# A change to a kernel

A Trainium2 kernel in Tile. Each change is traced through the code before it is run; then its result is given, and at the end why.

## The inputs

From the reference program:

~~~python
D_MODEL = 1024
BATCH = 1
SEQ = 2048
DEPTH = 1
CHUNK = 64
MIX_WIDTH = D_MODEL
HG_WIDTH = MIX_WIDTH // 2
HG_HEAD_DIM = 128
HG_HEADS = HG_WIDTH // HG_HEAD_DIM
S5_WIDTH = MIX_WIDTH - HG_WIDTH
S5_GROUP = 16
S5_GROUPS = S5_WIDTH // S5_GROUP
S5_STATE = 64
IN_WIDTH = 4 * HG_WIDTH + S5_WIDTH
D_FF = ((8 * D_MODEL // 3) + 127) // 128 * 128
CONV_WIDTH = 3
EPS = 1e-6
DT_MIN = 1e-3
DT_MAX = 1e-1
kernel_name = "hgrn2_s5_parallel_hybrid_block"
_drawn_inputs = setup_inputs
def setup_inputs(seed: int = 0) -> dict:
    key = jax.random.key(seed)
    ks = jax.random.split(key, 24)
    f32 = jnp.float32
    def nrm(k, shape, s):
        return jax.random.normal(k, shape, f32) * s
    def gain(k, shape):
        return 1.0 + 0.02 * jax.random.normal(k, shape, f32)
    a_im = jnp.broadcast_to(jnp.pi * jnp.arange(S5_STATE, dtype=f32), (DEPTH, S5_GROUPS, S5_STATE))
    return {
        "x": nrm(ks[0], (BATCH, SEQ, D_MODEL), 1.0),
        "in_norm_g": gain(ks[1], (DEPTH, D_MODEL)),
        "w_in": nrm(ks[2], (DEPTH, D_MODEL, IN_WIDTH), D_MODEL ** -0.5),
        "hg_lb": nrm(ks[3], (DEPTH + 1, HG_WIDTH), 0.1),
        "hg_norm_g": gain(ks[4], (DEPTH, HG_WIDTH)),
        "s5_a_re": -0.5 * jnp.exp(nrm(ks[5], (DEPTH, S5_GROUPS, S5_STATE), 0.02)),
        "s5_a_im": jnp.array(a_im),
        "s5_log_dt": jax.random.uniform(ks[6], (DEPTH, S5_GROUPS), f32, math.log(DT_MIN), math.log(DT_MAX)),
        "s5_b_re": nrm(ks[7], (DEPTH, S5_GROUPS, S5_STATE, S5_GROUP), (2 * S5_GROUP) ** -0.5),
        "s5_b_im": nrm(ks[8], (DEPTH, S5_GROUPS, S5_STATE, S5_GROUP), (2 * S5_GROUP) ** -0.5),
        "s5_c_re": nrm(ks[9], (DEPTH, S5_GROUPS, S5_GROUP, S5_STATE), S5_STATE ** -0.5),
        "s5_c_im": nrm(ks[10], (DEPTH, S5_GROUPS, S5_GROUP, S5_STATE), S5_STATE ** -0.5),
        "s5_d": nrm(ks[11], (DEPTH, S5_WIDTH), 1.0),
        "s5_w_glu": nrm(ks[12], (DEPTH, S5_WIDTH, S5_WIDTH), S5_WIDTH ** -0.5),
        "s5_b_glu": nrm(ks[13], (DEPTH, S5_WIDTH), 0.01),
        "w_out": nrm(ks[14], (DEPTH, MIX_WIDTH, D_MODEL), MIX_WIDTH ** -0.5),
        "ffn_norm_g": gain(ks[15], (DEPTH, D_MODEL)),
        "w_up": nrm(ks[16], (DEPTH, D_MODEL, 2 * D_FF), D_MODEL ** -0.5),
        "conv_w": nrm(ks[17], (DEPTH, CONV_WIDTH, 2 * D_FF), CONV_WIDTH ** -0.5),
        "conv_b": nrm(ks[18], (DEPTH, 2 * D_FF), 0.01),
        "w_down": nrm(ks[19], (DEPTH, D_FF, D_MODEL), D_FF ** -0.5),
        "final_norm_g": gain(ks[20], (D_MODEL,)),
    }
def setup_inputs(seed=0):
    import zlib
    import numpy as np
    out = dict(_drawn_inputs(seed))
    spreads = {}
    factors = {'in_norm_g': 2.828,
     'hg_norm_g': 6.844,
     's5_a_re': 8.0,
     's5_b_re': 3.457,
     's5_b_im': 3.448,
     's5_c_re': 3.442,
     's5_c_im': 3.46,
     's5_b_glu': 8.0,
     'ffn_norm_g': 4.178,
     'conv_b': 8.0,
     'final_norm_g': 2.953}
    for name, (base, spread) in spreads.items():
        noise = np.random.default_rng([zlib.crc32(name.encode()), seed]).standard_normal(out[name].shape)
        drawn = base * np.exp(spread * noise) if base else spread * noise
        out[name] = __import__('jax').numpy.asarray(drawn.astype(out[name].dtype))
    for name, factor in factors.items():
        out[name] = (out[name] * factor).astype(out[name].dtype)
    return out
~~~

## The kernel

This version passes the check below. Parts that the changes do not touch are left out, as marked.

~~~python
import math
from collections import defaultdict
from contextlib import ExitStack
import numpy as np
import concourse.bass as bass
from concourse import mybir
F32 = mybir.dt.float32
F32R = mybir.dt.float32r
I32 = mybir.dt.int32
AF = mybir.ActivationFunctionType
ALU = mybir.AluOpType
PSUM = bass.MemoryType.PSUM
DRAM = bass.MemoryType.DRAM
P = 128
SEQ = 2048
D = 1024
KT = D // P
HALF = 1024
BLK = 512
# ... lines 20 to 23 left out
NCH = HALF // TS
# ... lines 25 to 27 left out
C_HGG, C_LB0, C_LB1, C_BGL, C_FFG, C_ING = 0, 4, 8, 12, 16, 24
C_CW = 32
C_CB = C_CW + 3 * 44
NPAR = C_CB + 44
# ... lines 32 to 37 left out
def _body(ctx, tc, A, out, dbg=None):
    nc = tc.nc
    VE, SC, GP, PE = nc.vector, nc.scalar, nc.gpsimd, nc.tensor
    dma = nc.sync.dma_start
    def tt(eng, o, a, b, op):
        eng.tensor_tensor(o, a, b, op=op)
    def mul(o, a, b, eng=VE):
        eng.tensor_tensor(o, a, b, op=ALU.mult)
    def add(o, a, b, eng=VE):
        eng.tensor_tensor(o, a, b, op=ALU.add)
    def sub(o, a, b, eng=VE):
        eng.tensor_tensor(o, a, b, op=ALU.subtract)
    def ts(o, a, s1, op0, s2=None, op1=None, eng=VE):
        if op1 is None:
            eng.tensor_scalar(o, a, s1, None, op0=op0)
        else:
            eng.tensor_scalar(o, a, s1, s2, op0=op0, op1=op1)
    def stt(o, a, s, b, op0, op1, eng=VE):
        eng.scalar_tensor_tensor(o, a, s, b, op0=op0, op1=op1)
    dp = ctx.enter_context(tc.tile_pool(name="dram", bufs=1, space=DRAM))
    u_d = dp.tile([512, TS, 2 * NCH], F32, name="u_d")
    y_d = dp.tile([512, TS, 2 * NCH], F32, name="y_d")
    og_d = dp.tile([512, SEQ], F32, name="og_d")
# ... lines 61 to 66 stand in the diff
    sm = ctx.enter_context(tc.tile_pool(name="sm", bufs=2))
    xp = ctx.enter_context(tc.tile_pool(name="xp", bufs=4, side="right"))
    ident = cp.tile([P, P], F32, name="ident")
    mask = cp.tile([P, P], I32, name="mask")
    par = cp.tile([P, NPAR], F32, name="par")
    rst = cp.tile([P, SEQ // P], F32, name="rst")
    def x_tile(dt=F32):
        return xp.tile([P, D], dt, tag="x", name="xt")
    def rsqrt_mean(ss, n, width, tag, out=None, pool=None):
        pool = pool or sm
        v = pool.tile([P, n], F32, tag=tag + "v", name="rs_v")
        ts(v, ss, 1.0 / width, ALU.mult, EPS, ALU.add)
        yi = pool.tile([P, n], I32, tag=tag + "i", name="rs_i")
        ts(yi, v.bitcast(I32), 1, ALU.logical_shift_right)
        y = out if out is not None else pool.tile([P, n], F32, tag=tag + "y", name="rs_y")
        ts(y.bitcast(I32), yi, -1.0, ALU.mult, float(0x5F3759DF), ALU.add)
        t = pool.tile([P, n], F32, tag=tag + "t", name="rs_t")
        for _ in range(3):
            stt(t, y, -0.5, y, ALU.mult, ALU.mult)
            mul(t, t, v)
            stt(y, t, 1.5, y, ALU.add, ALU.mult)
# ... lines 88 to 103 stand in the diff
    def xn_tiles(pool, tb, tag):
        return [[pool.tile([P, 4, BLK], F32R, tag=f"{tag}{p}{tb}{kh}", name=f"{tag}{p}{tb}{kh}") for kh in range(2)]
                for p in "hl"]
    def first_tiles():
        return [[[fa.tile([P, BLK], F32R, tag=f"n{p}{kh}{q}", name=f"n{p}") for q in range(4)] for kh in range(2)]
                for p in "hl"]
    p2w = ExitStack()
    p2 = ctx.enter_context(ExitStack())
    ps_pj = p2.enter_context(tc.tile_pool(name="ps_pj", bufs=2, space=PSUM))
    ps_s5 = p2.enter_context(tc.tile_pool(name="ps_s5", bufs=2, space=PSUM))
    with ExitStack() as p1:
        p1l = ExitStack()
        xnp = p1l.enter_context(tc.tile_pool(name="xnp", bufs=1))
        cs = p1l.enter_context(tc.tile_pool(name="cs", bufs=1))
        wp = p1l.enter_context(tc.tile_pool(name="wp", bufs=2))
        sp = p1.enter_context(tc.tile_pool(name="sp", bufs=1, side="right"))
        hp = p1.enter_context(tc.tile_pool(name="hp", bufs=1, side="right"))
        ps_tr = p1.enter_context(tc.tile_pool(name="ps_tr", bufs=2, space=PSUM))
        ps_od = p1.enter_context(tc.tile_pool(name="ps_od", bufs=2, space=PSUM))
        def x_load(blk, tags=None):
            xs = []
            for j in range(4):
                src = A["xt"][blk, j]
                if tags is None:
                    xt = x_tile()
                    dma(xt, src)
                    xs += halves(xt)
                else:
                    for i in range(2):
                        xs.append(hp.tile([P, BLK], F32, tag=tags[j], name="xt_" + tags[j], bufs=2))
                        dma(xs[-1], src[:, i * BLK : (i + 1) * BLK])
            return xs
        def x_square(xs):
            acc = hp.tile([P, BLK], F32, tag="ks", name="xacc")
            for k in range(KT):
                sq = hp.tile([P, BLK], F32, tag=("vt", "kst")[k % 2], name="sq") if k else acc
                SC.activation(sq, xs[k], AF.Square)
# ... lines 141 to 143 left out
        def x_rstd(acc):
            ps = ps_tr.tile([P, 4], F32, tag="tr", name="ps_ss")
            for i in range(4):
                PE.matmul(ps[:, i : i + 1], acc[:, i * P : (i + 1) * P], ones, start=True, stop=True)
            return rsqrt_mean(ps, 4, D, "x")
        def x_spread(r, tb):
            VE.tensor_copy(rc[tb], r)
            ps = ps_tr.tile([P, 4, P], F32, tag="tr", name="ps_r")
            for i in range(4):
                PE.transpose(ps[:, i], r[:, i : i + 1].to_broadcast([P, P]), ident)
            SC.activation(rx[tb], ps.rearrange("p i t -> p (i t)"), AF.Copy)
        def x_split(xs, xn, k):
            g = par[:, C_ING + k : C_ING + k + 1]
            h = xn[0][k // 4][:, k % 4]
            SC.activation(h, xs[k], AF.Copy, scale=g)
            stt(xn[1][k // 4][:, k % 4], xs[k], g, h.bitcast(F32), ALU.mult, ALU.subtract)
        def load_w(cb, n=1, between=(), hf=0):
            wh = wp.tile([P, KT * P], F32R, tag="wh", name="wh")
            wl = wp.tile([P, KT * P], F32R, tag="wl", name="wl")
            if hf and cb >= 4:
# ... lines 164 to 166 left out
            raw = wp.tile([P, KT * P], F32, tag="wraw", name="wraw")
            for i in range(n):
                q = slice(i * D // n, (i + 1) * D // n)
                dma(raw[:, q], A["win"][cb].rearrange("p k c -> p (k c)")[:, q])
                split(raw[:, q], wh[:, q], wl[:, q], VE)
                if between:
                    between[i]()
            if cb >= 4:
                GP.dma_start(ws_d[cb - 4][:, 0], wh.bitcast(F32))
                GP.dma_start(ws_d[cb - 4][:, 1], wl.bitcast(F32))
            return wh, wl
        def project(w, xn, pool=ps_pj, tag="pj"):
            wh, wl = w
            ps = pool.tile([P, BLK], F32, tag=tag, name="ps_pj")
            for kt in range(KT):
# ... lines 182 to 184 left out
                PE.matmul(ps, a, xh, start=(kt == 0), stop=False)
                PE.matmul(ps, a, xl, start=False, stop=False)
                PE.matmul(ps, b, xh, start=False, stop=(kt == KT - 1))
            return ps
        def dve_exp(o, x, n, tag):
# ... lines 190 to 194 left out
            ts(k, k, magic, ALU.subtract)
            stt(xc, k, -0.693359375, xc, ALU.mult, ALU.add)
            stt(xc, k, 2.12194440e-4, xc, ALU.mult, ALU.add)
            p = cs.tile([P, n], F32, tag=tag + "c", name="ex_c", bufs=1)
            ts(p, xc, EXP_C[7], ALU.mult)
            for i in range(6, 0, -1):
                stt(p, p, EXP_C[i], xc, ALU.add, ALU.mult)
            ki = cs.tile([P, n], I32, tag=tag + "d", name="ex_d", bufs=1)
            ts(ki, k, 127.0, ALU.add, 8388608.0, ALU.mult)
            stt(o, p, 1.0, ki.bitcast(F32), ALU.add, ALU.mult)
        def dve_sincos(co, si, ph, n, tag):
# ... lines 206 to 210 left out
            ts(k, k, magic, ALU.subtract)
# ... lines 212 to 215 left out
            stt(r, k, -c1, ph, ALU.mult, ALU.add)
            stt(r, k, -c2, r, ALU.mult, ALU.add)
            stt(r, k, -c3, r, ALU.mult, ALU.add)
            mul(r2, r, r)
            ts(s, r2, 1.0 / 362880, ALU.mult)
            stt(s, s, -1.0 / 5040, r2, ALU.add, ALU.mult)
            stt(s, s, 1.0 / 120, r2, ALU.add, ALU.mult)
            stt(s, s, -1.0 / 6, r2, ALU.add, ALU.mult)
# ... lines 224 to 226 left out
            stt(c, c, 1.0 / 40320, r2, ALU.add, ALU.mult)
            stt(c, c, -1.0 / 720, r2, ALU.add, ALU.mult)
            stt(c, c, 1.0 / 24, r2, ALU.add, ALU.mult)
            stt(c, c, -0.5, r2, ALU.add, ALU.mult)
# ... lines 231 to 246 left out
            sub(a, a, b)
            mul(co, a, sg)
        def cmul(o_re, o_im, ar, ai, br, bi, tmp, eng=VE, neg_im=False):
            mul(o_re, ar, br, eng)
            mul(tmp, ai, bi, eng)
            sub(o_re, o_re, tmp, eng)
            mul(o_im, ar, bi, eng)
            mul(tmp, ai, br, eng)
            if neg_im:
                stt(o_im, o_im, -1.0, tmp, ALU.mult, ALU.subtract, eng)
            else:
                add(o_im, o_im, tmp, eng)
# ... lines 259 to 261 left out
        def lower_bound():
            l8 = cs.tile([P, 8], F32, tag="l8", name="l8", bufs=1)
            mx = cs.tile([P, 4], F32, tag="lmx", name="lmx", bufs=1)
            tt(VE, mx, par[:, C_LB0 : C_LB0 + 4], par[:, C_LB1 : C_LB1 + 4], ALU.max)
            sub(l8[:, 0:4], par[:, C_LB0 : C_LB0 + 4], mx)
            sub(l8[:, 4:8], par[:, C_LB1 : C_LB1 + 4], mx)
# ... lines 268 to 293 left out
        def s5_params():
# ... lines 295 to 309 left out
            GP.memset(pw[0][:, :, 0:1], 1.0)
            GP.memset(pw[1][:, :, 0:1], 0.0)
# ... lines 312 to 321 left out
            for s in range(8):
                GP.tensor_copy(pr[0][:, :, s], pw[0][:, :, 7 - s])
# ... lines 324 to 353 left out
            def renorm(c, s, w):
                t1 = big("z2", [P, n, w])
                t2 = big("zi", [P, n, w])
# ... lines 357 to 377 left out
        class S5:
# ... lines 379 to 406 left out
                ps = ps_s5.tile([P, BLK], F32, tag="s5", name="ps_wt")
# ... lines 408 to 413 left out
            def scan(self):
                p0 = self.p0
                b = ps_s5.tile([P, 2, 2, NCH], F32, tag="s5", name="ps_b")
# ... lines 417 to 425 left out
                t2 = sp.tile([P, 2, 2, NCH], F32, tag="z2", name="z2")
# ... lines 427 to 432 left out
                t3 = sp.tile([P, 2, 2, NCH + 1], F32, tag="z2", name="z3")
# ... lines 434 to 442 left out
                self.x = x = sp.tile([P, 2, 2, NCH], F32, tag="xs", name="xs")
# ... lines 444 to 472 left out
                    kp = ps_s5.tile([32, 2, P], F32, tag="s5", name="ps_k")
# ... lines 474 to 497 left out
                y = ps_s5.tile([P, 2, 2, NCH], F32, tag="s5", name="ps_y")
# ... lines 499 to 510 left out
        class Unit:
# ... lines 512 to 537 left out
                self.kt = kt = hp.tile([P, 4, 3, 64], F32, tag="kt", name="kt", bufs=2)
# ... lines 539 to 567 left out
            def flip(self, src, tag, bufs, scale=None):
                ps = ps_tr.tile([P, 4, P], F32, tag="tr", name="ps_" + tag)
                for i in range(4):
                    PE.transpose(ps[:, i], src[:, i], ident)
                dst = hp.tile([P, 4, P], F32, tag=tag, name=tag, bufs=bufs)
                if scale is None:
                    SC.activation(dst, ps, AF.Copy)
                else:
                    for i in range(4):
                        SC.activation(dst[:, i], ps[:, i], AF.Copy, scale=scale[:, i : i + 1])
                return dst
# ... lines 579 to 584 left out
                z = hp.tile([P, BLK], F32, tag="on", name="z")
# ... lines 586 to 588 left out
            def states(self):
# ... lines 590 to 592 left out
                self.st = st = hp.tile([P, 3, P], F32, tag="st", name="st")
# ... lines 594 to 597 left out
                for i in range(4):
                    dst = c if i == 3 else st[:, i]
# ... lines 600 to 604 left out
            def outputs(self):
# ... lines 606 to 613 left out
                ss = sm.tile([P, 4], F32, tag="oss", name="oss")
# ... lines 615 to 618 left out
                self.on = on = hp.tile([P, 4, P], F32, tag="on", name="on")
# ... lines 620 to 629 left out
        def y_gelu(b):
            ys = []
            for j in range(2):
# ... lines 633 to 638 left out
                SC.activation(w, y, AF.Square)
                ts(w, w, GA * 0.044715, ALU.mult, GA, ALU.add)
                mul(w, w, y)
                SC.activation(w, w, AF.Sigmoid)
                mul(y, y, w)
                ys.append(y)
            return ys
        todo = defaultdict(list)
        def at(slot, fn, *args):
            todo[slot].append((fn, args))
        for hf in range(2):
            for h in range(HEADS):
                s0 = 40 * hf + 8 + 8 * h
                for tb in range(2):
                    u = Unit(h, hf, tb)
                    todo["unit", hf, h, tb] = u
# ... lines 655 to 661 left out
            for bt in range(8):
                s0 = 40 * hf + 10 + (27 * bt + 6) // 8
                b = S5(hf, bt)
# ... lines 665 to 674 left out
        GP.memset(ones, 1.0)
        dma(par, A["par"])
        x0 = []
        xn = [xn_tiles(xnp, 0, "x"), None]
        def x_first(j):
            xt = x_tile()
            dma(xt, A["xt"][0, j])
            x0.extend(halves(xt))
# ... lines 683 to 686 left out
        dma(ident, A["ident"])
        acc = x_square(x0)
        dma(mask, A["mask"])
        for i in range(2):
            GP.memset(attms[i], 0.0)
        GP.memset(inj, 0.0)
        uorder = [(0, 0), (1, 0), (2, 0), (3, 0), (2, 1), (3, 1), (0, 1), (1, 1)]
        fetch = {0: 2, 1: 3, 4: 0, 5: 1, 6: 4, 38: 0, 39: 1}
        for hf in range(2):
            for n in range(40):
                slot = 40 * hf + n
                cb, tb = uorder[n] if n < 8 else (n // 2, n % 2)
                if slot == 39:
                    nxt = xn_tiles(xnp, 0, "x")
                    for k in range(KT):
                        x_split(x0, nxt, k)
                ps = project(W[cb], xn[tb], *((ps_s5, "s5") if slot in (2, 3) else ()))
                nf = fetch.get(n, n // 2 + 1 if n >= 8 and n % 2 == 0 else None)
                if nf is not None and slot < 78:
                    W[nf] = load_w(nf, 2 if slot < 2 else 1, hf=int(slot >= 38))
                if slot == 0:
                    x_spread(x_rstd(acc), 0)
                if n == 1:
                    if hf == 0:
                        x1 = x_load(1, ("k", "eb", "vn", "gs"))
                    xn[1] = xn_tiles(xnp, 1, "x")
                    for k in range(KT):
# ... lines 714 to 723 left out
                if slot == 39:
                    xn[0] = nxt
                    x1 = x_load(3)
                    x_spread(r1, 0)
                if cb < 4:
# ... lines 729 to 733 left out
                    c0 = hf * NCH + tb * 64
                    dma(u_d[cb * P : (cb + 1) * P, :, c0 : c0 + 64], t)
                else:
                    h, kind = (cb - 4) // 4, (cb - 4) % 4
                    u = todo["unit", hf, h, tb]
                    (u.gate, u.query, u.value, u.gatez)[kind](ps)
                for fn, args in todo.pop(slot, ()):
# ... lines 741 to 749 left out
                if slot == 77:
                    graw = []
                    for cb in range(4):
                        if cb % 2 == 0:
                            raw = x_tile()
                        graw.append(halves(raw)[cb % 2])
                        dma(graw[cb], A["wglu"][cb].rearrange("p k c -> p (k c)"))
                    oraw = {}
                    for kt in range(2):
                        raw = sp.tile([P, D], F32, tag="wt", name="oraw", bufs=2)
                        dma(raw, A["wout"][kt])
                        oraw[kt] = halves(raw)
                    for kt, tags in enumerate((("tw", "te"), ("zi", "z2"), ("z", "kr"), ("ug", "mt"), ("tv", "tv"), ("k", "k")), 2):
# ... lines 763 to 769 left out
        for cb in range(4):
            split(graw[cb], wg[0][cb], wg[1][cb], VE)
        def y_split(y):
            gp = [wop.tile([P, 4, BLK], F32R, tag=f"g{p}", name=f"g{p}") for p in range(2)]
            for kt in range(4):
                split(y[kt // 2][:, (kt % 2) * BLK : (kt % 2 + 1) * BLK], gp[0][:, kt], gp[1][:, kt], VE)
            return gp
        def glu_mm(gp, cb, pool, tag):
            ps = pool.tile([P, BLK], F32, tag=tag, name="ps_glu")
            for kt in range(4):
                a = wg[0][cb][:, kt * P : (kt + 1) * P]
                PE.matmul(ps, a, gp[0][:, kt], start=(kt == 0), stop=False)
                PE.matmul(ps, a, gp[1][:, kt], start=False, stop=False)
                PE.matmul(ps, wg[1][cb][:, kt * P : (kt + 1) * P], gp[0][:, kt], start=False, stop=(kt == 3))
            return ps
        def split_out(kt, raws, eng):
            for j in range(2):
                q = slice(j * BLK, (j + 1) * BLK)
                split(raws[j], wo[0][kt][:, q], wo[1][kt][:, q], eng)
        g0 = y_split(y0)
        wo = [[None] * KT, [None] * KT]
        for kt in (2, 3, 4, 5, 0, 1, 6, 7):
            for p in range(2):
                wo[p][kt] = wop.tile([P, D], F32R, name=f"wo{p}{kt}")
        for kt in range(4):
            split_out(kt, oraw[kt], VE)
        pglu = []
        for n, slot in enumerate(sorted(k for k in todo if not isinstance(k, tuple))):
            for fn, args in todo[slot]:
                fn(*args)
            pglu.append(glu_mm(g0, n, *((ps_pj, "pj") if n < 2 else (ps_s5, "s5"))))
            if n == 1:
                for kt in range(4, KT):
                    split_out(kt, oraw[kt], VE)
        while len(pglu) < 4:
            n = len(pglu)
            pglu.append(glu_mm(g0, n, *((ps_pj, "pj") if n < 2 else (ps_s5, "s5"))))
# ... lines 807 to 813 left out
    mx = p2.enter_context(tc.tile_pool(name="mx", reuse_waits="tile", bufs=2, side="right"))
    p2.enter_context(p2w)
    ps_o = p2.enter_context(tc.tile_pool(name="ps_o", reuse_waits="tile", bufs=4, space=PSUM))
    def og_parts(b):
        parts = [[], []]
        for h in range(HEADS):
            if h % 2 == 0:
                og = x_tile()
            oq = og[:, (h % 2) * BLK : (h % 2 + 1) * BLK]
            dma(oq, og_d[h * P : (h + 1) * P, b * BLK : (b + 1) * BLK])
            for p in range(2):
                parts[p].append(mx.tile([P, BLK], F32R, tag=f"m{p}{h}", name="ogp", bufs=1))
            split(oq, parts[0][h], parts[1][h], VE if b == 0 and h < 2 else GP)
        return parts
    def glu_out(y, cb, ps, parts):
        z = mx.tile([P, BLK], F32, tag="junk" if cb % 2 else "z", name="z", bufs=1)
        SC.activation(z, ps, AF.Sigmoid, bias=par[:, C_BGL + cb : C_BGL + cb + 1])
# ... lines 831 to 834 left out
        SC.activation(hv, zv, AF.Copy)
        sub(zp[1].rearrange("p (c s) -> p c s", s=TS), zv, hv.bitcast(F32))
        for p in range(2):
            parts[p].append(zp[p])
    def out_tile(b, i, parts, ss, weave=(), then=None):
        weave = list(weave)
        t0 = b * BLK + i * P
        xt = mx.tile([P, D], F32, tag="x2", name="x2")
        dma(xt, A["x"][t0 : t0 + P, :])
        tq = slice(i * P, (i + 1) * P)
        pss = [ps_o.tile([P, BLK], F32, tag="o", name="ps_out") for _ in range(2)]
        for kt in range(KT):
            for lp, rp, first, last in ((0, 0, kt == 0, False), (0, 1, False, False), (1, 0, False, kt == KT - 1)):
                for nh in range(2):
                    PE.matmul(pss[nh], parts[lp][kt][:, tq], wo[rp][kt][:, nh * BLK : (nh + 1) * BLK],
                              start=first, stop=last)
            if weave and kt % 2:
                weave.pop(0)()
        if then:
            then()
        for nh in range(2):
            q = slice(nh * BLK, (nh + 1) * BLK)
            add(xt[:, q], xt[:, q], pss[nh])
# ... lines 858 to 876 stand in the diff
            h = pool.tile([P, BLK], F32R, tag="wh", name="uh", bufs=8)
            l = pool.tile([P, BLK], F32R, tag="wl", name="ul", bufs=8)
            split(s, h, l, eng)
# ... lines 880 to 892 stand in the diff
        }
        return made, [ops[k] for k in MAKE]
    def raw_up(f):
        raws = []
        for j in range(2):
            raw = W3["pool"].tile([P, D], F32, tag="raw", name="uraw", bufs=3)
            dma(raw, A["wup"][2 * f + j].rearrange("p k c -> p (k c)"))
            raws.append(halves(raw))
        return raws
    def first_up():
# ... lines 903 to 916 stand in the diff
        if b < 3:
            parts[b + 1] = [[], []]
        else:
            W3["raw"] = []
            for j in range(4):
# ... lines 922 to 930 stand in the diff
                if i == 0:
                    y = y_gelu(b + 1)
# ... lines 933 to 946 stand in the diff
        p3w.close()
        return
    with ExitStack() as p3:
        pa = p3.enter_context(ExitStack())
        pa.enter_context(p3w)
        fb = pa.enter_context(tc.tile_pool(name="fb", reuse_waits="tile", bufs=1))
        fx = pa.enter_context(tc.tile_pool(name="fx", reuse_waits="tile", bufs=6, side="right"))
        ps_c = pa.enter_context(tc.tile_pool(name="ps_c", reuse_waits="tile", bufs=2, space=PSUM))
# ... lines 955 to 1000 stand in the diff
        def product(ps, w, t, fresh, weave=()):
            weave = list(weave)
            for kt in range(4):
                a = w[0][:, kt * P : (kt + 1) * P]
                b = w[1][:, kt * P : (kt + 1) * P]
                for l, r, first, end in ((a, t[0], kt == 0, False), (a, t[1], False, False), (b, t[0], False, kt == 3)):
                    PE.matmul(ps, l, r[kt], start=(fresh and first), stop=end, skip_group_check=not fresh)
                if weave:
                    weave.pop(0)()
        def conv(hf, cb, cin):
            if hf == 0:
                GP.memset(cin[:, 0:2], 0.0)
                GP.tensor_copy(halo[:, cb], cin[:, HALF : HALF + 2])
            else:
                GP.tensor_copy(cin[:, 0:2], halo[:, cb])
            c = wide()[:, 0:HALF]
            tap = [par[:, C_CW + 44 * j + cb : C_CW + 44 * j + cb + 1] for j in range(3)]
            SC.activation(c, cin[:, 2 : HALF + 2], AF.Identity, scale=tap[2], bias=par[:, C_CB + cb : C_CB + cb + 1])
            stt(c, cin[:, 1 : HALF + 1], tap[1], c, ALU.mult, ALU.add)
            stt(c, cin[:, 0:HALF], tap[0], c, ALU.mult, ALU.add)
            return c
        def unit(hf, f, w, tok, order, after, weave):
            bank = {k: ps_c.tile([P, BLK], F32, tag=k, name="ps_" + k) for k in ("u", "v", "w")}
            cg, cv = wide(), wide()
            lo, hi = slice(2, BLK + 2), slice(BLK + 2, HALF + 2)
            u, v, p2_ = bank["u"], bank["v"], bank["w"]
            done = {
                "P1": lambda: SC.activation(cg[:, lo], u, AF.Copy),
                "P5": lambda: SC.activation(cv[:, hi], v, AF.Copy),
                "P6": lambda: SC.activation(cg[:, hi], u, AF.Copy),
                "P2": lambda: add(cg[:, lo], cg[:, lo], p2_),
                "P7": lambda: add(cv[:, hi], cv[:, hi], u),
                "P3": lambda: add(cg[:, hi], cg[:, hi], v),
                "P4": lambda: SC.activation(cv[:, lo], u, AF.Copy),
            }
            home = {"P1": u, "P6": u, "P7": u, "P4": u, "P5": v, "P3": v, "P2": p2_}
            seen, gate = set(), None
            for k in order:
                product(home[k], w[k], tok[FACTOR[k]], k in ("P1", "P5", "P2"), weave.get(k, ()))
                done[k]()
                seen.add(k)
                if gate is None and {"P1", "P2", "P3", "P5", "P6"} <= seen:
                    gate = conv(hf, 2 * f, cg)
                    SC.activation(gate, gate, AF.Silu)
                if after:
                    after.pop(0)()
            val = conv(hf, 2 * f + 1, cv)
            mul(val, gate, val)
            (GP.dma_start if hf and f == NF - 1 else dma)(gv_d[f, :, hf * HALF : (hf + 1) * HALF], val)
# ... lines 1050 to 1058 stand in the diff
                last = f == NF - 1
                if not (hf and last):
                    raws = raw_up((f + 1) % NF)
                    w_next, ops = unit_weights(*raws)
# ... lines 1063 to 1082 stand in the diff
        fd = p3.enter_context(tc.tile_pool(name="fd", reuse_waits="tile", bufs=1))
        ps_d = p3.enter_context(tc.tile_pool(name="ps_d", reuse_waits="tile", bufs=1, space=PSUM))
        accs = []
        def load_acc(c):
            for m in range(2):
                t0 = (4 * c + 2 * m) * P
                dma(accs[c][m], h_d[t0 : t0 + 2 * P, :].rearrange("(i p) d -> p i d", p=P))
        def acc_of(t):
            return accs[t // 4][t % 4 // 2][:, t % 2]
        for n in range(8, NW):
            for p in "hl":
                fd.tile([P, BLK], F32R, tag=f"d{p}{n}", name="d" + p)
        fd.tile([P, 2, BLK // 2], F32R, tag="gh", name="gvh", bufs=NV)
        for c in range(4):
            accs.append([fd.tile([P, 2, D], F32, tag=f"acc{c}{m}", name="accp") for m in range(2)])
        fd.tile([P, 2, BLK], F32, tag="gr", name="graw", bufs=2)
        fd.tile([P, 2, BLK // 2], F32R, tag="gl", name="gvl", bufs=NV)
        slots = {"w": 0}
        def w_pair():
            n = slots["w"] % NW
            slots["w"] += 1
            if n < 8:
                return [fa.tile([P, BLK], F32R, tag=f"n{p}{n // 4}{n % 4}", name="d" + p) for p in "hl"]
            return [fd.tile([P, BLK], F32R, tag=f"d{p}{n}", name="d" + p) for p in "hl"]
        def v_pair():
            return [fd.tile([P, 2, BLK // 2], F32R, tag="g" + p, name="gv" + p, bufs=NV) for p in "hl"]
        def down_weights(fs):
            made, raw, src = {}, [], {}
            def load():
                for f in fs:
                    raw.append(halves(x_tile()))
                    dma(raw[-1][0], A["wdown"][f][:, 0:BLK])
                    dma(raw[-1][1], A["wdown"][f][:, BLK:D])
            def sums():
                (b11, b12), (b21, b22) = raw
                t1, t2, t4 = (fd.tile([P, BLK], F32, tag="ws", name="ws", bufs=6) for _ in range(3))
                sub(t1, b12, b11, GP)
                sub(t2, b22, t1, GP)
                sub(b12, b22, b12, GP)
                sub(t4, b21, t2, GP)
                src.update(P1=b11, P2=b21, P3=b22, P4=t4, P5=t1, P6=t2, P7=b12)
            def put(k):
                made[k] = w_pair()
                split(src[k], *made[k], VE)
            return made, load, sums, put
        def gated_tokens(pairs, c, eng):
            made, raw, tmp = {}, [], {}
            H2 = BLK // 2
            def load():
                for odd in range(2):
                    r = fd.tile([P, 2, BLK], F32, tag="gr", name="graw", bufs=2)
                    for j in range(2):
                        dma(r[:, j], gv_d[2 + 2 * pairs[j] + odd, :, c * BLK : (c + 1) * BLK])
                    raw.append((r[:, :, 0:H2], r[:, :, H2:BLK]))
            def put(k, t, eng):
                made[k] = v_pair()
                split(t, *made[k], eng)
            def summed(k, a, b, op):
                tmp[k] = fd.tile([P, 2, H2], F32, tag="gs", name="gs", bufs=3)
                tt(eng, tmp[k], a, b, op)
                put(k, tmp[k], VE)
            ops = {
                "P1": lambda: put("P1", raw[0][0], VE),
                "P5": lambda: summed("P5", raw[0][1], raw[1][1], ALU.add),
                "P6": lambda: summed("P6", tmp["P5"], raw[0][0], ALU.subtract),
                "P2": lambda: put("P2", raw[1][0], VE),
                "P7": lambda: summed("P7", raw[0][0], raw[0][1], ALU.subtract),
                "P3": lambda: summed("P3", raw[1][0], tmp["P6"], ALU.subtract),
                "P4": lambda: put("P4", raw[1][1], VE),
            }
            return made, load, ops
        HOME = {"P1": "u", "P6": "u", "P7": "u", "P4": "u", "P5": "v", "P3": "v", "P2": "w"}
        TO = {"P1": (0, 0), "P6": (0, 1), "P7": (1, 1), "P4": (1, 0), "P5": (1, 1), "P3": (0, 1), "P2": (0, 0)}
        def banks():
            return {k: ps_d.tile([P, 2, BLK], F32, tag=k, name="ps_d" + k, bufs=n) for k, n in (("u", 2), ("v", 1), ("w", 1))}
        def one_product(k, ps, i, wds, gv):
            fresh = k in ("P1", "P5", "P2")
            gh, gl = gv[k]
            n = 0
            for j in range(2):
                wh, wl = wds[j][k]
                for l, r in ((gh, wh), (gh, wl), (gl, wh)):
                    PE.matmul(ps[:, i], l[:, j, i * P : (i + 1) * P], r, start=(fresh and n == 0), stop=(n == 5),
# ... lines 1166 to 1178 left out
        def last_chunk(c, wds, gv):
            bank = banks()
            order = [(k, 0) for k in ("P1", "P2", "P5", "P6", "P3", "P7")] + [("P1", 1), ("P4", 0)]
            order += [(k, 1) for k in ("P2", "P5", "P6", "P3", "P7", "P4")]
            for k, i in order:
# ... lines 1184 to 1189 left out
                if k == "P3":
                    squares(4 * c + i, last=i == 1)
                elif k == "P4" or (k == "P7" and i == 1):
                    squares(4 * c + 2 + i, None if i == 0 else nh, last=True)
        at = {"tiles": [], "ss": None}
        late = []
        def squares(t, half=None, last=False):
            if at["ss"] is None:
                at["ss"] = sf.tile([P, 2, 4], F32, tag="fss", name="fss")
            n, ss, a = len(at["tiles"]), at["ss"], acc_of(t)
            junk = x_tile()
            if half is None:
                SC.activation(junk, a, AF.Square, accum_out=ss[:, 0, n : n + 1])
            else:
                q = slice(half * BLK, (half + 1) * BLK)
                SC.activation(junk[:, q], a[:, q], AF.Square, accum_out=ss[:, half, n : n + 1])
                if half:
                    return
                add(ss[:, 0, n : n + 1], ss[:, 0, n : n + 1], ss[:, 1, n : n + 1])
            at["tiles"].append(t)
            if last:
                late.append((at["tiles"], ss))
                at["tiles"], at["ss"] = [], None
        def scale(tiles, ss, split_last=False):
            n, r = len(tiles), []
            def one(j, t):
                a = acc_of(t)
                o = out[t * P : (t + 1) * P, :]
                if split_last and j == n - 1:
                    for k in range(2):
                        q = slice(k * BLK, (k + 1) * BLK)
                        stt(a[:, q], a[:, q], r[0][:, j : j + 1], fing[:, q], ALU.mult, ALU.mult)
                        dma(o[:, q], a[:, q])
                elif n == 4 and j % 2:
                    SC.activation(a, a, AF.Copy, scale=r[0][:, j : j + 1])
                    mul(a, a, fing, GP)
                    dma(o, a)
                else:
                    stt(a, a, r[0][:, j : j + 1], fing, ALU.mult, ALU.mult)
                    dma(o, a)
            return [lambda: r.append(rsqrt_mean(ss[:, 0, 0:n], n, D, f"f{n}", pool=sf))] + [
                (lambda j=j, t=t: one(j, t)) for j, t in enumerate(tiles)]
        def down(t, gv, wd):
# ... lines 1233 to 1236 left out
            for n, (j, lp, rp) in enumerate(terms):
                for nh in range(2):
                    PE.matmul(ps[:, nh], gv[j][lp][:, tq], wd[j][nh][rp], start=(n == 0), stop=(n == 5))
            add(acc, acc, ps.rearrange("p n d -> p (n d)"))
        def plain_weights():
            ws = []
            for f in range(2):
                raw = x_tile()
                dma(raw, A["wdown"][f])
                ws.append([])
                for q in halves(raw):
                    ws[-1].append(w_pair())
                    split(q, *ws[-1][-1], VE)
            return ws
        def plain_tokens(c):
            raw = x_tile().rearrange("p (f t) -> p f t", f=2) if c < 2 else fd.tile(
# ... lines 1253 to 1255 left out
            def ready():
                gs = []
                for f in range(2):
                    pair = [t.rearrange("p j t -> p (j t)") for t in v_pair()]
                    split(raw[:, f], *pair, VE)
                    gs.append(pair)
# ... lines 1262 to 1264 left out
        first = [0, 0] + [2 * (n // 4 + 1) for n in range(16)] + [0, 0]
        second = [2 * (n // 4) + 1 for n in range(NS)]
        steps = list(zip(first, second))
# ... lines 1268 to 1279 left out
        gsets = [gated_tokens(p, n % 4, VE if n == 0 else GP) for n, p in enumerate(steps)]
# ... lines 1281 to 1283 left out
        for c in range(4):
            for i in range(4):
                down(4 * c + i, first_g[c], first_w)
                if i == 0:
                    if c < 3:
                        first_g[c + 1] = first_g[c + 1]()
                    if c < 2:
# ... lines 1291 to 1293 left out
                        first_g.append(plain_tokens(c + 2))
# ... lines 1295 to 1305 left out
        coming = None
        for n in range(NS):
# ... lines 1308 to 1313 left out
            if n + 2 in comes or n + 1 in comes:
                if n + 2 in comes:
                    coming = weights_of(steps[n + 2][comes[n + 2]], n + 2)
# ... lines 1317 to 1345 left out
def _layout(inp):
# ... lines 1347 to 1352 left out
    order = [16, 17, 18, 19]
# ... lines 1354 to 1401 left out
~~~

## The check

Each version is built for the chip and then run in the instruction-level simulator with its race detector on. The run must end, and the outputs must be finite and agree with the reference within bounds. A version can fail by a data race, a semaphore race, a deadlock, NaN or inf, wrong values, a read of memory that it has not written, or a refusal by the build. The simulator fills memory that was never written with NaN and refuses most reads of bytes that still belong to an earlier tile. Tile gives a tile its slot at its first write; tiles of one tag take their slots in the order in which the code first writes them, while other ready work may be reordered; a deadlock over slots is found when the kernel is built. The race detector takes semaphore waits and drains, with what follows from them, as order. Queue order serves between TensorE's matmuls and transposes, except in the row-tile case below; on another engine it does not order a compute instruction's write after an earlier compute instruction's read, whatever the distance. It also counts as data races, when nothing orders them, two engines on one PSUM bank and 32-partition quadrant, reads included; two matmuls from different row tiles of one tiling mode into one bank and quadrant; and two Pool instructions in which different Q7 cores both read or both write the same 16 partitions, the cores being counted from each operand's start partition. A wait on an engine's compute instruction covers its earlier compute instructions. Most reads of SBUF or PSUM bytes last written under another tensor's name are refused, padding included.

## Change 1, to the kernel above

~~~diff
--- before.py
+++ after.py
@@ -61,6 +61,8 @@
     h_d = dp.tile([SEQ, D], F32, name="h_d")
     gv_d = dp.tile([NF, P, SEQ], F32, name="gv_d")
     ws_d = [dp.tile([P, 2, KT * P], F32, name=f"ws_d{i}") for i in range(16)]
+    tr_d = [{k: dp.tile([P, 4, BLK], F32, name=f"tr_{k}{hf}") for k in ("B11", "B21", "T1", "T2", "B22", "T3", "T4")}
+            for hf in range(2)]
     m_d = dp.tile([8, 32 * 8 * (MS - 16) + MS], F32, name="m_d")
     tb_d = dp.tile([8, 4, P, 512], F32, name="tb_d")
     cp = ctx.enter_context(tc.tile_pool(name="cp", bufs=1))
@@ -88,16 +90,6 @@
         return y
     def halves(t):
         return [t[:, 0:BLK], t[:, BLK:D]]
-    def block_flips(xs, gcol, dst, pool, tag):
-        def one(kt):
-            ps = pool.tile([P, BLK], F32, tag=tag, name="ps_x")
-            for i in range(4):
-                PE.transpose(ps[:, i * P : (i + 1) * P], xs[i][kt // 4][:, (kt % 4) * P : (kt % 4 + 1) * P], ident)
-            g = par[:, gcol + kt : gcol + kt + 1]
-            h = dst[0][kt // 4][kt % 4]
-            SC.activation(h, ps, AF.Copy, scale=g)
-            stt(dst[1][kt // 4][kt % 4], ps, g, h.bitcast(F32), ALU.mult, ALU.subtract)
-        return [(lambda kt=kt: one(kt)) for kt in range(KT)]
     def split(raw, h, l, eng=GP):
         SC.activation(h, raw, AF.Copy)
         sub(l, raw, h.bitcast(F32), eng)
@@ -858,19 +850,51 @@
             junk = mx.tile([P, BLK], F32, tag="junk", name="junk2", bufs=1)
             SC.activation(junk, xt[:, q], AF.Square, accum_out=ss[:, nh, i : i + 1])
         dma(h_d[t0 : t0 + P, :], xt)
-    def h_load(blk):
-        hs = []
-        for i in range(4):
-            t = 4 * blk + i
-            ht = x_tile()
-            dma(ht, h_d[t * P : (t + 1) * P, :])
-            SC.activation(ht, ht, AF.Copy, scale=rst[:, t : t + 1])
-            hs.append(halves(ht))
-        return hs
+    def token_rows(hf, q, pool, tag, first=None):
+        x, b = [], []
+        def load():
+            for j in range(2):
+                xt = x_tile().rearrange("p (i k c) -> p i k c", i=4, k=2)
+                for i in range(4):
+                    t = 8 * hf + 4 * j + i
+                    dma(xt[:, i], h_d[t * P : (t + 1) * P, :].rearrange("p (k q c) -> p k q c", k=2, q=4)[:, :, q])
+                    SC.activation(xt[:, i], xt[:, i], AF.Copy, scale=rst[:, t : t + 1])
+                x.append(xt)
+        def turned(j):
+            b.append(halves(x_tile()))
+            for k in range(2):
+                ps = pool.tile([P, BLK], F32, tag=tag, name="ps_x")
+                for i in range(4):
+                    PE.transpose(ps[:, i * P : (i + 1) * P], x[j][:, i, k], ident)
+                g = par[:, C_FFG + q + 4 * k : C_FFG + q + 4 * k + 1]
+                SC.activation(b[j][k], ps, AF.Copy, scale=g)
+        def sums():
+            (b11, b21), (b12, b22) = b
+            t1, t2 = halves(x_tile())
+            t3, t4 = halves(x_tile())
+            sub(t1, b12, b11)
+            sub(t2, b22, t1)
+            sub(t4, b21, t2)
+            sub(t3, b22, b12)
+            for k, t in dict(T1=t1, T2=t2, B22=b22, T3=t3, T4=t4).items():
+                dma(tr_d[hf][k][:, q], t)
+            for k, t in enumerate((b11, b21)):
+                if first:
+                    split(t, first[0][k][q], first[1][k][q], VE)
+                else:
+                    dma(tr_d[hf][("B11", "B21")[k]][:, q], t)
+        return [load, lambda: turned(0), lambda: turned(1), sums]
+    def token_load(hf, k):
+        rows = []
+        for p in range(2):
+            xt = x_tile()
+            dma(xt.rearrange("p (q t) -> p q t", q=2), tr_d[hf][k][:, 2 * p : 2 * p + 2])
+            rows += halves(xt)
+        return rows
     p3w = ExitStack()
     W3 = {}
     MAKE = ("P1", "P5", "P6", "P2", "P7", "P3", "P4")
-    def unit_weights(g, v):
+    def unit_weights(g, v, eng_s=GP):
         pool = W3["pool"]
         made, tmp = {}, {}
         def put(k, s, eng):
@@ -880,13 +904,13 @@
             made[k] = (h, l)
         def summed(k, a, b, op, eng):
             s = tmp[k] = pool.tile([P, BLK], F32, tag="st", name="us", bufs=3)
-            tt(GP, s, a, b, op)
+            tt(eng_s, s, a, b, op)
             put(k, s, eng)
         ops = {
             "P1": lambda: put("P1", g[0], VE),
-            "P5": lambda: summed("P5", v[0], v[1], ALU.add, GP),
+            "P5": lambda: summed("P5", v[0], v[1], ALU.add, eng_s),
             "P6": lambda: summed("P6", tmp["P5"], g[0], ALU.subtract, VE),
-            "P2": lambda: put("P2", g[1], GP),
+            "P2": lambda: put("P2", g[1], eng_s),
             "P7": lambda: summed("P7", g[0], v[0], ALU.subtract, VE),
             "P3": lambda: summed("P3", g[1], tmp["P6"], ALU.subtract, VE),
             "P4": lambda: put("P4", v[1], VE),
@@ -903,14 +927,14 @@
         p2w.close()
         W3["pool"] = p3w.enter_context(tc.tile_pool(name="fw", reuse_waits="tile", bufs=2))
         r = W3["raw"]
-        W3["w"], ops = unit_weights(r[0:2], r[2:4])
+        W3["w"], ops = unit_weights(r[0:2], r[2:4], VE)
         for op in ops:
             op()
     parts = [None] * 4
     parts[0] = og_parts(0)
     for cb in range(4):
         glu_out(y0, cb, pglu[cb], parts[0])
-    hn = [None, None]
+    hn = None
     for b in range(4):
         ss = sm.tile([P, 2, 4], F32, tag="hss", name="hss")
         weave = ()
@@ -922,9 +946,16 @@
                 raw = mx.tile([P, BLK], F32, tag=f"z{j % 2}{j // 2}", name="uraw")
                 dma(raw, A["wup"][j // 2].rearrange("p k c -> p (k c)")[:, (j % 2) * BLK : (j % 2 + 1) * BLK])
                 W3["raw"].append(raw)
-            hs = h_load(0)
-            hn[0] = first_tiles()
-            weave = block_flips(hs, C_FFG, hn[0], ps_s5, "s5")
+            hn = first_tiles()
+            rows = [token_rows(0, q, ps_s5, "s5", hn) for q in range(4)]
+            rows[0][0]()
+            weave = []
+            for q in range(4):
+                weave += [rows[q][1], rows[q][2]]
+                if q < 3:
+                    weave.append(lambda q=q: (rows[q][3](), rows[q + 1][0]()))
+                else:
+                    weave.append(rows[q][3])
         for i in range(4):
             out_tile(b, i, parts[b], ss, weave[4 * i : 4 * i + 4], first_up if (b, i) == (3, 3) else None)
             if b < 3:
@@ -933,14 +964,15 @@
                     gp = y_split(y)
                 for cb in ((), (0,), (1,), (2, 3))[i]:
                     glu_out(y, cb, glu_mm(gp, cb, ps_pj, "pj"), parts[b + 1])
-            elif i == 1:
-                hs = h_load(1)
         if b < 3:
             o = og_parts(b + 1)
             for p in range(2):
                 parts[b + 1][p] = o[p] + parts[b + 1][p]
         add(ss[:, 0], ss[:, 0], ss[:, 1])
-        rsqrt_mean(ss[:, 0], 4, D, "h", out=rst[:, 4 * b : 4 * b + 4])
+        rms = lambda b=b, ss=ss: rsqrt_mean(ss[:, 0], 4, D, "h", out=rst[:, 4 * b : 4 * b + 4])
+        if b < 3:
+            rms()
+    ahead = {k: token_load(0, k) for k in ("T1", "T2")}
     p2.close()
     if dbg == 2:
         dma(out["h"], h_d)
@@ -955,46 +987,12 @@
         halo = fx.tile([P, 44, 2], F32, name="halo", bufs=1)
         def wide():
             return fx.tile([P, HALF + 2], F32, tag="cv", name="cv")
-        def flip(xs, kt):
-            ps = ps_c.tile([P, BLK], F32, tag="x", name="ps_x")
-            for i in range(4):
-                PE.transpose(ps[:, i * P : (i + 1) * P], xs[i][kt // 4][:, (kt % 4) * P : (kt % 4 + 1) * P], ident)
-            return ps
-        def token_sums(xs, first, tok):
-            tok.update({k: [[t[:, q] for q in range(4)] for t in
-                            (fb.tile([P, 4, BLK], F32R, tag=f"{k}{p}", name=f"t{k}{p}") for p in "hl")]
-                        for k in ("T1", "T2", "T3", "T4", "B22")})
-            b = {}
-            def gained(q, j):
-                if j == 0:
-                    b[q] = wide()
-                kt = q + 4 * j
-                SC.activation(b[q][:, j * BLK : (j + 1) * BLK], flip(xs, kt), AF.Copy,
-                              scale=par[:, C_FFG + kt : C_FFG + kt + 1])
-            def part(k, q, s, eng):
-                split(s, tok[k][0][q], tok[k][1][q], eng)
-            def sums(q):
-                b12, b22 = b[q][:, 0:BLK], b[q][:, BLK:D]
-                h11, l11 = (first[p][0][q].bitcast(F32) for p in range(2))
-                h21, l21 = (first[p][1][q].bitcast(F32) for p in range(2))
-                t12, t34 = wide(), wide()
-                t1, t2, t3, t4 = t12[:, 0:BLK], t12[:, BLK:D], t34[:, 0:BLK], t34[:, BLK:D]
-                sub(t1, b12, h11)
-                sub(t1, t1, l11)
-                part("T1", q, t1, VE)
-                sub(t3, b22, b12, GP)
-                sub(t2, b22, t1)
-                part("T2", q, t2, VE)
-                part("B22", q, b22, GP)
-                part("T3", q, t3, GP)
-                sub(t4, h21, t2)
-                add(t4, t4, l21)
-                part("T4", q, t4, VE)
-            def one(q, j):
-                gained(q, j)
-                if j:
-                    sums(q)
-            return [(lambda q=q, j=j: one(q, j)) for q in range(4) for j in range(2)]
+        def token_split(rows, k, dst):
+            if k not in dst:
+                t = [fb.tile([P, 4, BLK], F32R, tag=f"{k}{p}", name=f"t{k}{p}") for p in "hl"]
+                dst[k] = [[t[p][:, q] for q in range(4)] for p in range(2)]
+            for q in range(4):
+                split(rows[q], dst[k][0][q], dst[k][1][q], VE)
         FACTOR = {"P1": "B11", "P2": "B21", "P3": "B22", "P4": "T4", "P5": "T1", "P6": "T2", "P7": "T3"}
         NORMAL = ("P1", "P5", "P6", "P2", "P7", "P3", "P4")
         EDGE = ("P1", "P2", "P5", "P6", "P3", "P7", "P4")
@@ -1050,9 +1048,23 @@
         def first_block(tok, first):
             tok["B11"] = [first[p][0] for p in range(2)]
             tok["B21"] = [first[p][1] for p in range(2)]
+        def coming(hf, dst, order):
+            got = {}
+            def one(n):
+                if n:
+                    token_split(got.pop(order[n - 1]), order[n - 1], dst)
+                if n < len(order):
+                    got[order[n]] = token_load(hf, order[n])
+            return [(lambda n=n: one(n)) for n in range(len(order) + 1)]
+        for k in ("T1", "T2", "B22", "T3", "T4"):
+            for p in "hl":
+                fb.tile([P, 4, BLK], F32R, tag=f"{k}{p}", name=f"t{k}{p}")
         tok = {}
-        first_block(tok, hn[0])
-        sums = token_sums(hs, hn[0], tok)
+        first_block(tok, hn)
+        for k in ("T1", "T2"):
+            token_split(ahead[k], k, tok)
+        rest = coming(0, tok, ("B22", "T3", "T4"))
+        rows = [token_rows(1, q, ps_c, "x") for q in range(4)]
         w = W3["w"]
         for hf in range(2):
             for f in range(NF):
@@ -1063,20 +1075,26 @@
                 else:
                     w_next, ops = None, []
                 weave = {}
-                if f == 0:
-                    weave = {"P1": sums[0:4], "P2": sums[4:8]}
+                if f == 0 and hf == 0:
+                    weave = {k: [op] for k, op in zip(("P1", "P2", "P5", "P6"), rest)}
+                elif f == 0:
+                    weave = {"P1": [rest[5]], "P2": [rest[6]], "P5": [rest[7]]}
                 elif last and hf == 0:
-                    hs = h_load(2)
-                    nxt = first_tiles()
-                    fl = block_flips(hs, C_FFG, nxt, ps_c, "x")
-                    weave = {"P5": fl[0:2], "P6": fl[2:4], "P3": fl[4:6], "P7": fl[6:8]}
+                    nxt = {}
+                    first_block(nxt, first_tiles())
+                    rest = coming(1, nxt, ("B11", "B21", "T1", "T2", "B22", "T3", "T4"))
+                    rest[0]()
+                    weave = {k: [op] for k, op in zip(("P5", "P6", "P7", "P4"), rest[1:5])}
+                elif hf == 0 and f % 4 == 2 and f < 18:
+                    weave = {"P4": [rows[f // 4][0]]}
+                elif hf == 0 and f % 4 == 3 and f < 19:
+                    weave = {"P1": [rows[f // 4][1]], "P5": [rows[f // 4][2]], "P6": [rows[f // 4][3]]}
                 unit(hf, f, w, tok, EDGE if f == 0 or last else NORMAL, ops, weave)
                 w = w_next
+                if (hf, f) == (0, 0):
+                    rms()
                 if last and hf == 0:
-                    hs = h_load(3)
-                    tok = {}
-                    first_block(tok, nxt)
-                    sums = token_sums(hs, nxt, tok)
+                    tok = nxt
         pa.close()
         NW, NV = 16, 8
         sf = p3.enter_context(tc.tile_pool(name="sf", bufs=2))
~~~

### Trace

1. The hunks, in order.
   - H1: 14 DRAM tiles `tr_{k}{hf}`, each [P,4,512].
   - H2: `block_flips` is removed.
   - H3: `h_load` becomes `token_rows` and `token_load`, using tag "x" of `xp` (4 slots), `rst`, `h_d`, `tr_d` and a PSUM tag that is passed in. `unit_weights` gains `eng_s`.
   - H4: P5 sums and P2 puts follow `eng_s`, and `first_up` passes VE.
   - H5: the b=3 weave is rebuilt over `first_tiles()` and `ps_s5`.
   - H6: `h_load(1)` is gone, the last `rsqrt_mean` is deferred as `rms`, and `ahead` is loaded.
   - H7: `flip` and `token_sums` become `token_split`.
   - H8: `coming`, placeholder fb tiles and `rows` for the second half are added.
   - H9: the weave schedule of the f loop changes.

2. H1 names. Could two tiles collide? B11 gives `tr_B110` and `tr_B111`, T1 gives `tr_T10` and `tr_T11`, and B21, B22, T2, T3 and T4 are likewise distinct. `tr_B110` and `tr_B210` are never written, so any read of them would matter. The hf=0 readers are `ahead` (T1, T2) and `coming(0, tok, ("B22", "T3", "T4"))`. B11 and B21 are read only by `coming(1, ...)`.

3. Index mapping of `token_rows`. `"p (k q c) -> p k q c", k=2, q=4` puts column k*512+q*128+c at [k,q,c], so `[:, :, q]` has shape [P,2,128] and holds k-tiles q and q+4. The destination `xt[:, i]` of "p (i k c)" is also [P,2,128]. With hf=0, j runs over tokens 0..511 and 512..1023 through t = 4j+i. For hf=1, t = 8..11 and 12..15. `C_FFG + q + 4 * k` is the matching gain. `turned(j)` fills b[j] = (k=0, k=1), and `(b11, b21), (b12, b22) = b` unpacks it: the first index is the k half and the second is the token block. The old code took b12 as k-tile q of the second block and h21 as k-tile q+4 of the first, which agrees.

4. The sums. The new code has t1=b12-b11, t2=b22-t1, t4=b21-t2 and t3=b22-b12. The old code had t1=b12-h11-l11, t3=b22-b12, t2=b22-t1 and t4=h21-t2+l21. The values are equal up to rounding. FACTOR is unchanged.

5. DRAM round trip. `dma(tr_d[hf][k][:, q], t)` writes [P,512] at q. `token_load` reads `2 * p : 2 * p + 2` into the view "p (q t)", q=2, and halves then give rows 2p and 2p+1 in order 0,1,2,3. All tiles are F32, so no cast is asked of the HWDGE queue. The Trainium skill says that a DMA reading what an earlier DMA wrote needs the first one's completion semaphore. Both sides name the same DRAM tile, so the access history yields that wait.

6. b=3 weave count. Each q contributes `rows[q][1]`, `rows[q][2]` and one closing entry, which makes 12 in all. `out_tile` pops one at odd kt, four a tile: tiles 0, 1 and 2 take 4 each, and tile 3 gets an empty slice. Is anything dropped? Entry 11 is `rows[3][3]`, popped at kt=7 of tile 2, so all four q are finished. `lambda q=q` binds q, and `rows` is rebound only later, in p3.

7. `rst` for these rows. hf=0 needs columns 0..7, which the `rms()` calls at b=0 and b=1 write. hf=1 needs 8..15. Columns 8..11 come at b=2. Columns 12..15 come from the lambda of b=3, called at `(hf, f) == (0, 0)`. The first reader is `rows[0][0]` at f=2, traced later. `ss=ss` binds the b=3 tile, `sm` stays open in ctx, and no later "hss" tile is asked for.

8. Slots of "x", four of them, in the b=3 weave. load takes A,B; turned(0) takes C; turned(1) takes D. In sums, t1/t2 need A's slot, whose last readers are the transposes of `x[0]`, already traced. t3/t4 need B, likewise. The next load needs C and D, whose readers are the subs, the splits and the b22 DMA, all traced in sums before `rows[q + 1][0]()`. No wait points forward. The middle trip q=1 starts with t12/t34 older than its two loads; turned then waits on their DMAs out, also earlier. After q=3, `ahead` takes four slots, and nothing requests "x" until both are split: `first_up` takes its raws from mx, and `raw_up` uses the W3 pool.

9. `coming` for hf=0 has 4 ops. In EDGE order P1 loads B22, P2 splits B22 and loads T3, P5 splits T3 and loads T4, and P6 splits T4. The readers are P5 (T1) and P6 (T2), both split beforehand, then P3 (B22), P7 (T3) and P4 (T4), each after its split. `tok[FACTOR[k]]` is looked up when the product begins, so no KeyError occurs.

10. Middle trips. f = 2, 6, 10 and 14 satisfy `f % 4 == 2 and f < 18` and load rows 0..3 in P4. f = 3, 7, 11 and 15 run turned(0), turned(1) and sums in P1, P5, P6. With `first=None`, B11 and B21 also go to DRAM. The transposes write tag "x" of ps_c, a bank apart from u, v and w, so their start flags do not touch an open group. The Trainium skill confines that clearing to the bank and quadrants written.

11. Last f of hf=0. Does a split overwrite a live factor? `coming(1, ...)` has 8 ops, op 0 before the unit. EDGE runs P1 (B11) and P2 (B21) first. P5's weave writes the new B11, P6's the new B21, P7's the new T1 (old read in P5), and P4's the new T2 (old read in P6). Every reader of the old tile is traced already, so the bufs=1 slots wait backwards only. In hf=1, P1 writes B22, P2 writes T3 and P5 writes T4, ahead of P3, P7 and P4. Old B22, T3 and T4 ended in the previous unit. At most four x tiles are live: two being split and two being loaded.

12. Placeholders in fb: the same tags and shapes are requested again in `token_split`. The unwritten ones hold no slot, since a slot comes at first write. Ten tiles of 8 KiB is what the old `token_sums` asked for. In PSUM, ps_c keeps u, v, w and x at 2 banks each, eight in total.

13. Engines. `first_up` with VE makes the sums and subtractions on SBUF tiles, legal there. "st" has 3 slots; the fourth tile (P3) reuses P5's, last read by P6's sum and P5's own split. VE reads PSUM nowhere in `token_rows`; ACT evacuates. The Pool engine loses work and gets no PSUM operand.

14. Removed names: `block_flips`, `flip`, `h_load`, `token_sums` and `hs` have no remaining use in the printed lines. `hn` is now the tile list itself, and `first_block(tok, hn)` with `first[0][k][q]` matches its [p][kh][q] nesting. Lines left out are not judged.

15. Weighing. No fault was found. The riskiest new access is `rst[:, 12:16]`, produced late; it is closed by `if (hf, f) == (0, 0): rms()`, ahead of the f=2 loads. Next come the x slots, closed by the order of requests in steps 8 and 11. The forecast is that the version passes, with some residual risk in pool placement and scheduling that are not visible.

Verdict before the run: it passes the check (chance of passing: 85 in 100).

### Result

The version passed the check. It also gave the right result on a Trainium2 chip.

## Why change 1 passed

A near version deadlocked:

~~~text
DeadlockException: Deadlock detected!
Tile xt_7863 (needed by I-7867, InstTensorTensor from kernel.py::49) is waiting for a slot of tag 'x' of pool 'xp' (bufs=4); all of that tag's slots are held by xt_7794, xt_7819, xt_7853, xt_7862.
Tile ps_x_7926 (needed by I-7927, InstMatmult from kernel.py::868) is waiting for a slot of tag 's5' of pool 'ps_s5' (bufs=2); all of that tag's slots are held by ps_x_7890, ps_x_7896.
Tile uraw_8535 (needed by I-8536, InstDMACopy from kernel.py::923) is waiting for a slot of tag 'raw' of pool 'fw' (bufs=3); all of that tag's slots are held by uraw_8325, uraw_8327, uraw_8533.
[cut]
~~~

From that version to this one:

~~~diff
--- before.py
+++ after.py
@@ -954,5 +954,5 @@
                 weave += [rows[q][1], rows[q][2]]
                 if q < 3:
-                    weave.append(lambda q=q: (rows[q + 1][0](), rows[q][3]()))
+                    weave.append(lambda q=q: (rows[q][3](), rows[q + 1][0]()))
                 else:
                     weave.append(rows[q][3])
~~~

The place most easily broken is the four-slot tag `x` of pool `xp` during the b = 3 weave. For one q, `load` holds two slots, and the two `turned` calls take the other two for `b[0]` and `b[1]`. `sums` then needs two tiles for t1/t2 and t3/t4. They fit because the loaded rows were last read by the transposes.

The line `(rows[q][3](), rows[q + 1][0]())` keeps this true. `sums` takes the spent row slots, and only then does the next load take the slots of the b tiles.

The near version ran the load first. Its two new row tiles took the spent slots while both b tiles still awaited their reads in `sums`. The message fits: `xt_7863`, needed by an `InstTensorTensor` at kernel.py::49 (`sub`), waits while `xt_7794`, `xt_7819`, `xt_7853` and `xt_7862` hold all four slots. The numbers suggest which they are: `xt_7862` directly precedes `xt_7863`, as the two `x_tile()` calls in `sums` do, and I-7867 fits the fourth subtraction, `sub(t3, b22, b12)`. So these are likely the two b tiles, the second new row tile and the t1/t2 tile, and the t3/t4 tile is the one without a slot; the first new row tile was likely released once its transposes, ready work of the next q, had run. The writes of t3 and t4 read both b tiles and t2, so those three tiles cannot be released before them. The second new row tile awaits transposes traced later. Those transposes likely need `ps_x_7926`, which waits because the two `s5` tiles cannot be evacuated into the next b tile, itself queued for an `x` slot. The wait on `uraw_8535` likely follows from this.

The deciding rule, slots given at first write in code order within a tag, comes from the stated check, and the message agrees. The near version gives no program for a chip.

The trace in hindsight. Step 8 decided it: it counts the four `x` slots and closes with the readers "all traced in sums before `rows[q + 1][0]()`", exactly the order that the near version reverses. Recounted: 14 DRAM tiles, 12 weave entries, four loads at f = 2, 6, 10 and 14, 8 ops in the second `coming`, and 8 PSUM banks in ps_c all hold. Step 15 ranks the late `rst` columns above the `x` slots; the near run shows the slot order to be a real edge, while a version with `rms` misplaced was not run. Steps 14 and 15 leave unprinted lines and pool placement open; the pass settles both for this build.

To carry over. When a software-pipelined load shares a Tile tag with its consumer's temporaries, count that tag's slots in first-write order and check that each reused slot's last reader is traced before the tile that takes it, especially where one stage's sums and the next stage's load share a step.
